# Hybrid state-space and attention transformer block with gated feed-forward network

A Trainium2 kernel in Tile, and a series of changes to it. Each change is traced through the code, then its result is given.

The kernel streams weight units of 1024 columns from `wall` through four `raw` slots, the last six through two `rawl` slots. It splits each unit into F32R `hi` and `lo` parts, and three matmuls per tile add hi·hi, hi·lo and lo·hi into PSUM. In `begin_unit` and `end_unit` it issues short vector operations from the list `dvq`, results waiting in `posts`, and one step of each generator in `running`, among them the forget gate, the state-space scan and one attention generator per head. The generators share five `bg` PSUM slots and the projections share three `mm` slots, while flags in `st` tell a generator when its inputs have been issued. Gating, output projection, a convolved feed-forward network and a closing norm follow, with pools opened and closed along the way.

## The inputs

The reference program's inputs, by name, type and shape:

~~~text
x: float32 [1, 256, 2048]
meta: float32 [16, 2048]
g_mix: float32 [1, 2048]
w_in: float32 [1, 2048, 8200]
b_f: float32 [1, 8]
lam_re: float32 [1, 64, 64]
lam_im: float32 [1, 64, 64]
log_dt: float32 [1, 64]
b_re: float32 [1, 64, 64, 16]
b_im: float32 [1, 64, 64, 16]
c_re: float32 [1, 64, 16, 64]
c_im: float32 [1, 64, 16, 64]
d_skip: float32 [1, 1024]
w_glu: float32 [1, 1024, 4096]
w_attn_o: float32 [1, 1024, 2048]
w_out: float32 [1, 2048, 2048]
g_ffn: float32 [1, 2048]
w_up: float32 [1, 2048, 11264]
conv_w: float32 [1, 3, 5632]
conv_b: float32 [1, 5632]
w_down: float32 [1, 5632, 2048]
g_final: float32 [2048]
~~~

## The kernel

This version passes the check below.

~~~python
import math
from collections import deque
import numpy as np
import concourse.bass as bass
import concourse.tile as tile
from concourse import mybir
F32 = mybir.dt.float32
F32R = mybir.dt.float32r
I32 = mybir.dt.int32
AF = mybir.ActivationFunctionType
ALU = mybir.AluOpType
PSUM = bass.MemoryType.PSUM
DRAM = bass.MemoryType.DRAM
P = 128
D = 2048
KT = D // P
L = 272
T0 = 14
NT = L - T0
NO = 256
H = 8
QB = 86
QN = 3
S_T = 32
NJ = L // 2
J0 = T0 // 2
NY = NJ - J0
DFF = 5632
FT = DFF // P
EPS = 1e-6
UNIT = 1024
C_GMIX, C_GFFN, C_CW, C_CB, C_DSK, C_LR, C_LI, C_LDT, C_BF, N_PRM = 0, 16, 32, 164, 208, 216, 248, 280, 312, 313
K_ID, K_M16, K_GL, K_SEL, K_ONE, N_CST = 0, 128, 256, 258, 266, 394
U_B = 16
U_GB = U_B + 48
U_AO = U_GB + 32
U_GA = U_AO + 16
U_GLU = U_GA + 32
U_OUT = U_GLU + 32
U_UP = U_OUT + 32
U_DN = U_UP + 4 * FT
N_UNITS = U_DN + 2 * FT
def hybrid_block(tc, hT, wall, wf, prm, cst, bc, gfin, out):
    nc = tc.nc
    V, A, G, PE = nc.vector, nc.scalar, nc.gpsimd, nc.tensor
    pools = {}
    def open_pool(key, **kw):
        cm = tc.tile_pool(name=key, **kw)
        pools[key] = (cm, cm.__enter__())
        return pools[key][1]
    def close_pool(key):
        pools.pop(key)[0].__exit__(None, None, None)
    sched = tc.manual_schedule()
    sched.__enter__()
    const = open_pool("const", bufs=1)
    dram = open_pool("dram", bufs=1, space=DRAM)
    wpool = open_pool("wpool", bufs=1)
    apool = open_pool("apool", bufs=1, side="right")
    LOAD_AHEAD, CAST_AHEAD = 6, 2
    raws, his, los = {}, {}, {}
    dvq = deque()
    popped = [0]
    running = []
    st = {}
    def dv(n=1):
        for _ in range(n):
            if dvq:
                popped[0] += 1
                dvq.popleft()()
    def load(i, parts=1):
        if i >= N_UNITS or i in raws:
            return
        raws[i] = wpool.tile([P, UNIT], F32, tag="raw", name=f"raw{i}", bufs=4)
        n = UNIT // parts
        for c in range(parts):
            nc.sync.dma_start(raws[i][:, c * n:(c + 1) * n], wall[i][:, c * n:(c + 1) * n])
    def cast(i, parts=1):
        if i >= N_UNITS:
            return
        w = raws.pop(i)
        hi = wpool.tile([P, UNIT], F32R, tag="hi", name=f"hi{i}", bufs=3)
        lo = wpool.tile([P, UNIT], F32R, tag="lo", name=f"lo{i}", bufs=3)
        if parts == 1:
            A.copy(hi, w)
        cuts = [0, 344, 688, UNIT] if dvq else [0, UNIT]
        if parts > 1:
            cuts = list(range(0, UNIT + 1, UNIT // parts))
        for a, b in zip(cuts, cuts[1:]):
            if parts > 1:
                A.copy(hi[:, a:b], w[:, a:b])
            V.tensor_sub(lo[:, a:b], w[:, a:b], hi[:, a:b].bitcast(F32))
            dv()
        his[i], los[i] = hi, lo
    csb = const.tile([P, N_CST], F32, name="csb")
    psb = const.tile([P, N_PRM], F32, name="psb")
    ident = csb[:, K_ID:K_ID + P]
    glm = csb[:, K_GL:K_GL + 2]
    ones = csb[:, K_ONE:K_ONE + P]
    hgH = apool.tile([P, KT, L], F32R, name="hgH")
    hgL = apool.tile([P, KT, L], F32R, name="hgL")
    rstd = const.tile([P, L], F32, name="rstd")
    ssq = const.tile([P, L], F32, name="ssq")
    def newton_rsqrt(dst, src, pool, n, tag, emit=lambda f: f()):
        p = dst.shape[0]
        x, nh, t = (pool.tile([p, n], F32, name=tag + c) for c in "xht")
        bi = pool.tile([p, n], I32, name=tag + "i")
        emit(lambda: V.tensor_scalar(x, src, 1.0 / D, EPS, ALU.mult, ALU.add))
        emit(lambda: V.tensor_single_scalar(bi, x.bitcast(I32), 1, ALU.logical_shift_right))
        emit(lambda: V.tensor_scalar(nh, x, -0.5, None, ALU.mult))
        emit(lambda: V.tensor_scalar(dst.bitcast(I32), bi, -1.0, 1597463007.0, ALU.mult, ALU.add))
        for _ in range(3):
            emit(lambda: V.tensor_mul(t, dst, dst))
            emit(lambda: V.tensor_mul(t, t, nh))
            emit(lambda: V.scalar_tensor_tensor(dst, t, 1.5, dst, ALU.add, ALU.mult))
    mix = open_pool("mix", bufs=1)
    agH = mix.tile([P, H, NT], F32R, name="agH")
    agL = mix.tile([P, H, NT], F32R, name="agL")
    gb = mix.tile([P, KT, NT], F32, name="gb")
    fq = mix.tile([QB, QN, H], F32, name="fq")
    nF_d = dram.tile([H, L], F32, name="nF_d")
    ssm = open_pool("ssm", bufs=1)
    u = ssm.tile([P, 8, 2, NJ], F32, name="u")
    acoef = ssm.tile([P, 4, S_T], F32, name="acoef")
    Bc = ssm.tile([P, 2, S_T, 2, 16], F32, name="Bc")
    Cc = ssm.tile([P, 2, S_T, 2, 16], F32, name="Cc")
    K0 = ssm.tile([P, 8, P], F32, name="K0")
    qp = open_pool("qkv", bufs=1, side="right")
    fgp = open_pool("fgp", bufs=1, side="right")
    pro = open_pool("pro", bufs=1, side="right")
    h = pro.tile([P, KT, L], F32, name="h")
    wfs = pro.tile([P, KT, 32], F32, name="wfs")
    bcs = pro.tile([P, 4, S_T, 16], F32, name="bcs")
    cp = open_pool("coef", bufs=1, side="right")
    nc.scalar.dma_start(psb, prm)
    nc.sync.dma_start(h[:, 0:1, :], hT[:, 0:1, :])
    load(0, 4)
    nc.sync.dma_start(h[:, 1:2, :], hT[:, 1:2, :])
    load(1)
    nc.sync.dma_start(h[:, 2:5, :], hT[:, 2:5, :])
    load(2)
    nc.sync.dma_start(h[:, 5:10, :], hT[:, 5:10, :])
    load(3)
    nc.sync.dma_start(h[:, 10:16, :], hT[:, 10:16, :])
    def hg_prep(kt):
        if kt >= KT:
            return
        g = psb[:, C_GMIX + kt:C_GMIX + kt + 1]
        A.activation(hgH[:, kt, :], h[:, kt, :], AF.Copy, scale=g)
        V.scalar_tensor_tensor(hgL[:, kt, :], h[:, kt, :], g, hgH[:, kt, :].bitcast(F32),
                               ALU.mult, ALU.subtract)
        sq = pro.tile([P, L], F32, tag="sq", name=f"sq{kt}", bufs=2)
        A.activation(sq if kt else ssq, h[:, kt, :], AF.Square)
        if kt:
            V.tensor_add(ssq, ssq, sq)
    class Coef:
        def __init__(self, pool, p, n, tag):
            self.pool, self.p, self.n, self.tag, self.k, self.spare = pool, p, n, tag, 0, []
        def new(self):
            if self.spare:
                return self.spare.pop()
            self.k += 1
            return self.pool.tile([self.p, self.n], F32, name=f"{self.tag}{self.k}")
        def free(self, *ts):
            self.spare.extend(ts)
        def ts(self, x, s1, o1, s2=None, o2=None, dst=None):
            r = self.new() if dst is None else dst
            if s2 is None:
                dvq.append(lambda: V.tensor_scalar(r, x, s1, None, o1))
            else:
                dvq.append(lambda: V.tensor_scalar(r, x, s1, s2, o1, o2))
            return r
        def tt(self, x, y, op, dst=None):
            r = self.new() if dst is None else dst
            dvq.append(lambda: V.tensor_tensor(r, x, y, op))
            return r
        def stt(self, x, s, o1, y, o2, dst=None):
            r = self.new() if dst is None else dst
            dvq.append(lambda: V.scalar_tensor_tensor(r, x, s, y, o1, o2))
            return r
        def recip(self, x):
            dvq.append(lambda: V.reciprocal(x, x))
        def horner(self, x, cs):
            q = self.ts(x, cs[0], ALU.mult)
            for c in cs[1:]:
                self.stt(q, c, ALU.add, x, ALU.mult, dst=q)
            return q
        def exp_parts(self, x):
            magic = 12582912.0 + 127.0
            x = self.ts(x, -87.0, ALU.max, 88.0, ALU.min)
            t = self.ts(x, 1.4426950408889634, ALU.mult, magic, ALU.add)
            k = self.ts(t, -magic, ALU.add)
            r = self.stt(k, -0.693359375, ALU.mult, x, ALU.add, dst=x)
            self.stt(k, 2.12194440e-4, ALU.mult, r, ALU.add, dst=r)
            self.free(k)
            em1 = self.horner(r, [1.0 / math.factorial(n) for n in range(8, 0, -1)])
            self.free(r)
            dvq.append(lambda: V.tensor_single_scalar(t.bitcast(I32), t.bitcast(I32), 23, ALU.logical_shift_left))
            return t, em1
        def exp(self, x):
            pw, em1 = self.exp_parts(x)
            self.free(pw)
            return self.stt(em1, 1.0, ALU.add, pw, ALU.mult, dst=em1)
    def queue_coefs():
        c = Coef(cp, P, S_T, "cf")
        lr, li = psb[:, C_LR:C_LR + S_T], psb[:, C_LI:C_LI + S_T]
        rd = c.tt(lr, lr, ALU.mult)
        l2 = c.tt(li, li, ALU.mult)
        c.tt(rd, l2, ALU.add, dst=rd)
        c.recip(rd)
        dt = c.exp(psb[:, C_LDT:C_LDT + S_T])
        pw, em1 = c.exp_parts(c.tt(lr, dt, ALU.mult, dst=l2))
        mm1 = c.tt(pw, em1, ALU.mult, dst=em1)
        c.stt(pw, -1.0, ALU.add, mm1, ALU.add, dst=mm1)
        phi = c.stt(li, 0.5, ALU.mult, dt, ALU.mult, dst=dt)
        t = c.ts(phi, 1.0 / math.pi, ALU.mult, 12582912.0, ALU.add, dst=pw)
        c.ts(t, -12582912.0, ALU.add, dst=t)
        for part in (3.140625, 9.67502593994140625e-4, 1.509957990978376432e-7):
            c.stt(t, -part, ALU.mult, phi, ALU.add, dst=phi)
        s2 = c.tt(phi, phi, ALU.mult, dst=t)
        q = c.horner(s2, [(-1.0) ** n / math.factorial(2 * n + 1) for n in range(7, 0, -1)])
        sn = c.stt(q, 1.0, ALU.add, phi, ALU.mult, dst=phi)
        c.free(q)
        q = c.horner(s2, [(-1.0) ** n / math.factorial(2 * n) for n in range(8, 0, -1)])
        cs_sn = c.stt(q, 1.0, ALU.add, sn, ALU.mult, dst=q)
        cm1 = c.stt(sn, -2.0, ALU.mult, sn, ALU.mult, dst=sn)
        mag = c.ts(mm1, 1.0, ALU.add, dst=s2)
        nr = c.tt(mag, cm1, ALU.mult, dst=cm1)
        c.tt(nr, mm1, ALU.add, dst=nr)
        aim = c.stt(cs_sn, 2.0, ALU.mult, mag, ALU.mult, dst=cs_sn)
        are = c.ts(nr, 1.0, ALU.add, dst=mm1)
        a2r, a2i = acoef[:, 0, :], acoef[:, 3, :]
        w = c.tt(aim, aim, ALU.mult, dst=mag)
        c.tt(are, are, ALU.mult, dst=a2r)
        c.tt(a2r, w, ALU.subtract, dst=a2r)
        c.ts(a2r, 1.0, ALU.mult, dst=acoef[:, 1, :])
        c.stt(are, 2.0, ALU.mult, aim, ALU.mult, dst=a2i)
        c.ts(a2i, -1.0, ALU.mult, dst=acoef[:, 2, :])
        zr = c.tt(nr, lr, ALU.mult)
        c.tt(aim, li, ALU.mult, dst=w)
        c.tt(zr, w, ALU.add, dst=zr)
        c.tt(zr, rd, ALU.mult, dst=zr)
        zi = c.tt(aim, lr, ALU.mult)
        c.tt(nr, li, ALU.mult, dst=w)
        c.tt(zi, w, ALU.subtract, dst=zi)
        c.tt(zi, rd, ALU.mult, dst=zi)
        c.tt(zr, are, ALU.mult, dst=rd)
        c.tt(zi, aim, ALU.mult, dst=w)
        ar = c.tt(rd, w, ALU.subtract, dst=rd)
        c.tt(zr, aim, ALU.mult, dst=w)
        ai = c.tt(zi, are, ALU.mult)
        c.tt(ai, w, ALU.add, dst=ai)
        def cmul(e, tag, dre, dim, xr, xi, yr, yi, conj):
            ca = cp.tile([P, S_T, 16], F32, name="ca" + tag)
            cb = cp.tile([P, S_T, 16], F32, name="cb" + tag)
            q = dvq.append if e is V else (lambda f: f())
            xr, xi = (x.unsqueeze(2).broadcast_to([P, S_T, 16]) for x in (xr, xi))
            q(lambda: e.tensor_tensor(ca, yr, xr, ALU.mult))
            q(lambda: e.tensor_tensor(cb, yi, xi, ALU.mult))
            q(lambda: e.tensor_tensor(dre, ca, cb, ALU.add if conj else ALU.subtract))
            q(lambda: e.tensor_tensor(ca, yi, xr, ALU.mult))
            q(lambda: e.tensor_tensor(cb, yr, xi, ALU.mult))
            q(lambda: e.tensor_tensor(dim, ca, cb, ALU.subtract if conj else ALU.add))
        G.tensor_copy(Cc[:, 0, :, 1, :], bcs[:, 2])
        G.tensor_scalar(Cc[:, 1, :, 1, :], bcs[:, 3], -1.0, None, ALU.mult)
        dvq.append(lambda: cmul(G, "c", Cc[:, 0, :, 0, :], Cc[:, 1, :, 0, :], are, aim,
                                Cc[:, 0, :, 1, :], Cc[:, 1, :, 1, :], True))
        dvq.append(lambda: cmul(G, "a", Bc[:, 0, :, 0, :], Bc[:, 1, :, 0, :], ar, ai, bcs[:, 0], bcs[:, 1], False))
        cmul(V, "b", Bc[:, 0, :, 1, :], Bc[:, 1, :, 1, :], zr, zi, bcs[:, 0], bcs[:, 1], False)
        dvq.append(lambda: st.update(coef=True))
    def bg_step(fine=False):
        for g in list(running):
            if fine and g is not st.get("fine"):
                continue
            try:
                next(g)
            except StopIteration:
                running.remove(g)
    def force(flag):
        while flag not in st:
            dv(2)
            bg_step()
    def forget_gen():
        pf = st["bg"].tile([P, 512], F32, tag="bg", name="pf")
        for r in range(4):
            for j in range(4):
                kt = 4 * r + j
                PE.matmul(pf[32 * j:32 * j + 32, :L], wfs[:, kt, :], h[:, kt, :], start=r == 0, stop=r == 3)
        fsb = fgp.tile([P, L], F32, name="fsb")
        A.copy(fsb, pf[:, :L])
        st["h_free"] = True
        yield
        pf2 = st["bg"].tile([P, 512], F32, tag="bg", name="pf2")
        PE.matmul(pf2[:H, :L], csb[:, K_SEL:K_SEL + H], fsb, start=True, stop=True)
        A.copy(fsb[:H], pf2[:H, :L])
        yield
        c = Coef(fgp, H, L, "fg")
        x = c.tt(fsb[:H], rstd[:H], ALU.mult)
        c.ts(x, psb[:H, C_BF:C_BF + 1], ALU.add, dst=x)
        na = c.stt(x, -1.0, ALU.mult, x, ALU.min)
        e = c.exp(na)
        s = c.ts(e, 2.0, ALU.add, dst=na)
        c.recip(s)
        c.tt(s, e, ALU.mult, dst=s)
        c.free(e)
        s2 = c.tt(s, s, ALU.mult)
        q = c.horner(s2, [1.0 / n for n in range(15, 1, -2)])
        c.stt(q, 1.0, ALU.add, s, ALU.mult, dst=q)
        c.ts(x, 0.0, ALU.min, dst=x)
        c.stt(q, -2.0, ALU.mult, x, ALU.add, dst=x)
        on, F = s, s2
        dvq.append(lambda: V.memset(on, 1.0))
        dvq.append(lambda: V.tensor_tensor_scan(F, on, x, 0.0, ALU.mult, ALU.add))
        nF = c.ts(F, -1.0, ALU.mult, dst=q)
        dvq.append(lambda: nc.sync.dma_start(nF_d, nF))
        dvq.append(lambda: st.update(F=True))
        while "F" not in st:
            yield
        yield
        pt = st["bg"].tile([P, 512], F32, tag="bg", name="pft")
        for i in range(QN):
            PE.transpose(pt[:QB, i * H:(i + 1) * H], F[:, T0 + QB * i:T0 + QB * (i + 1)], ident[:H, :H])
        yield
        A.copy(fq.rearrange("p i h -> p (i h)"), pt[:QB, :QN * H])
        close_pool("fgp")
        st["at"] = open_pool("at", bufs=1, side="right")
        st["forget"] = True
    def attn_gen(hh, q, k, v):
        while "forget" not in st:
            yield
        at, bg = st["at"], st["bg"]
        LK = [T0 + QB * (i + 1) for i in range(QN)]
        CH = [(0, LK[0]), (LK[0], LK[1]), (LK[1], LK[2])]
        fk = at.tile([QB, L], F32, tag="fk", name=f"fk{hh}", bufs=2)
        nc.sync.dma_start(fk, nF_d[hh:hh + 1, :].broadcast_to([QB, L]))
        sa = bg.tile([P, 512], F32, tag="bg", name=f"sa{hh}")
        sb = bg.tile([P, 512], F32, tag="bg", name=f"sb{hh}")
        sc = [sa[:QB, :LK[0]], sa[:QB, LK[0]:LK[0] + LK[1]], sb[:QB, :LK[2]]]
        for i in range(QN):
            PE.matmul(sc[i], q[:, QB * i:QB * (i + 1)], k[:, :LK[i]], start=True, stop=True)
        t = at.tile([QB, QN, L], F32, tag="t", name=f"t{hh}")
        for i in range(QN):
            A.activation(t[:, i, :LK[i]], sc[i], AF.Identity, bias=fq[:, i, hh:hh + 1])
        for i in range(QN):
            diag = t[:, i, LK[i] - QB:LK[i]]
            G.affine_select(diag, diag, pattern=[[-1, QB]], compare_op=ALU.is_ge, fill=-1e30,
                            base=0, channel_multiplier=1)
        pv = bg.tile([P, 512], F32, tag="bg", name=f"pv{hh}")
        for c, (a, b) in enumerate(CH):
            PE.transpose(pv[:b - a, c * P:(c + 1) * P], v[:, a:b], ident)
        st["S", hh] = True
        yield
        vT = at.tile([P, QN, P], F32, tag="vT", name=f"vT{hh}")
        n0 = CH[0][1]
        A.copy(vT[:n0, 0, :], pv[:n0, :P])
        A.copy(vT[:QB, 1:3, :].rearrange("p c d -> p (c d)"), pv[:QB, P:3 * P])
        nm = at.tile([QB, QN], F32, tag="nm", name=f"nm{hh}")
        rs = at.tile([QB, QN], F32, tag="rs", name=f"rs{hh}")
        pr = at.tile([QB, QN, L], F32, tag="pr", name=f"pr{hh}")
        for i in range(QN):
            V.tensor_tensor_reduce(out=t[:, i, :LK[i]], in0=t[:, i, :LK[i]], in1=fk[:, :LK[i]], scale=-1.0,
                                   scalar=3.0e38, op0=ALU.add, op1=ALU.min, accum_out=nm[:, i:i + 1])
            dv()
        for i in range(QN):
            A.activation(pr[:, i, :LK[i]], t[:, i, :LK[i]], AF.Exp, scale=-1.0, bias=nm[:, i:i + 1],
                         accum_out=rs[:, i:i + 1])
        yield
        V.reciprocal(rs, rs)
        dv()
        yield
        for i in range(QN):
            A.activation(pr[:, i, :LK[i]], pr[:, i, :LK[i]], AF.Copy, scale=rs[:, i:i + 1])
        yield
        pa = bg.tile([P, 512], F32, tag="bg", name=f"pa{hh}")
        pb = bg.tile([P, 512], F32, tag="bg", name=f"pb{hh}")
        dst = [pa[:, 0:NT], pb[:, 0:2 * QB], pb[:, 2 * QB:NT]]
        for c, (a, b) in enumerate(CH):
            for i in range(c, QN):
                PE.transpose(dst[c][:b - a, (i - c) * QB:(i - c + 1) * QB], pr[:, i, a:b], ident[:QB, :QB])
        pT = at.tile([P, 2, NT], F32, tag="pT", name=f"pT{hh}")
        A.copy(pT[:n0, 0, :], pa[:n0, :NT])
        A.copy(pT[:QB, 1, :], pb[:QB, :NT])
        yield
        po = bg.tile([P, 512], F32, tag="bg", name=f"po{hh}")
        PE.matmul(po[:, 0:NT], vT[:n0, 0, :], pT[:n0, 0, :], start=True, stop=False)
        PE.matmul(po[:, QB:NT], vT[:QB, 1, :], pT[:QB, 1, 0:2 * QB], start=False, stop=False)
        PE.matmul(po[:, 2 * QB:NT], vT[:QB, 2, :], pT[:QB, 1, 2 * QB:NT], start=False, stop=True)
        yield
        A.copy(agH[:, hh, :], po[:, :NT])
        V.tensor_sub(agL[:, hh, :], po[:, :NT], agH[:, hh, :].bitcast(F32))
        dv()
        st["attn", hh] = True
    def ssm_gen():
        while "coef" not in st or "h_free" not in st or "u" not in st:
            yield
        close_pool("coef")
        close_pool("pro")
        st["hp"] = open_pool("hp", bufs=1)
        up = open_pool("ssmu", bufs=1)
        u2 = up.tile([P, 16, NJ], F32, name="u2")
        u2v = u2.rearrange("p (mt pl) j -> p mt pl j", pl=2)
        for s4 in range(4):
            for ph in range(2):
                r = 64 * (s4 % 2) + 32 * ph
                nc.sync.dma_start(u2v[r:r + 32, :, s4 // 2, :], u[32 * s4:32 * s4 + 32, :, ph, :])
        st["fine"] = sg
        Hs = st["hp"].tile([P, 2, S_T, NJ + 1], F32, name="Hs")
        G.memset(Hs[:, :, :, 0], 0.0)
        yield
        bds, bts, pes = {}, {}, {}
        for t in range(16 + 3):
            if 0 <= t - 3 < 16:
                pr = t - 3
                for s2, pe_ in enumerate(pes[pr]):
                    A.copy(Hs[:, :, 2 * pr + s2, 1:], pe_[:, :2 * NJ].rearrange("p (r j) -> p r j", r=2))
                r = 64 * (pr % 2)
                V.tensor_mul(K0[r:r + 64, pr // 2, :].rearrange("p (a b) -> p a b", a=4),
                             pes[pr][0][r:r + 64, 2 * NJ:2 * NJ + 32].unsqueeze(1).broadcast_to([64, 4, 32]),
                             csb[r:r + 64, K_M16:K_M16 + P].rearrange("p (a b) -> p a b", a=4))
                dv()
                del pes[pr]
            if t < 16:
                bds[t] = up.tile([P, 2, 4, 2, 16], F32, tag="bd", name=f"bd{t}", bufs=3)
                for ri in range(2):
                    src = Bc[:, ri, 2 * t:2 * t + 2].rearrange("p s h c -> p (s h) c")
                    G.tensor_mul(bds[t][:, ri], src.unsqueeze(2).broadcast_to([P, 4, 2, 16]),
                                 glm.unsqueeze(1).unsqueeze(3).broadcast_to([P, 4, 2, 16]))
            if 0 <= t - 1 < 16:
                pt = st["bg"].tile([P, 512], F32, tag="bg", name=f"bt{t}")
                for ri in range(2):
                    PE.transpose(pt[:, ri * P:(ri + 1) * P], bds[t - 1][:, ri].rearrange("p a g c -> p (a g c)"), ident)
                bts[t - 1] = up.tile([P, 2, P], F32, tag="btS", name=f"btS{t}", bufs=2)
                A.copy(bts[t - 1].rearrange("p r n -> p (r n)"), pt[:, :2 * P])
            if 0 <= t - 2 < 16:
                pr = t - 2
                bt, bd = bts.pop(pr), bds.pop(pr)
                pes[pr] = []
                for s2 in range(2):
                    pe_ = st["bg"].tile([P, 512], F32, tag="bg", name=f"pe{t}_{s2}")
                    pes[pr].append(pe_)
                    rows = slice(64 * s2, 64 * s2 + 64)
                    for ri in range(2):
                        PE.matmul(pe_[:, ri * NJ:(ri + 1) * NJ], bt[rows, ri, :], u2[rows, pr, :], start=True, stop=True)
                for s2 in range(2):
                    s = 2 * pr + s2
                    r = 32 * (s % 4)
                    for ri in range(2):
                        rhs = Cc[:, ri, s, 1, :].unsqueeze(1).broadcast_to([P, 2, 16])
                        PE.matmul(pes[pr][0][r:r + 32, 2 * NJ:2 * NJ + 32],
                                  bd[:, ri, 2 * s2 + 1].rearrange("p g c -> p (g c)"), rhs,
                                  start=ri == 0, stop=ri == 1)
            yield
        close_pool("ssmu")
        sp = open_pool("scan", bufs=1)
        def step(j):
            pq = {}
            def g1():
                pq["p"] = sp.tile([P, 4, S_T], F32, tag="sp", name=f"sp{j}", bufs=2)
                V.tensor_mul(pq["p"][:, 0:2], Hs[:, :, :, j], acoef[:, 0:2])
                V.tensor_mul(pq["p"][:, 2:4], Hs[:, 1::-1, :, j], acoef[:, 2:4])
            def g2():
                pq["q"] = sp.tile([P, 2, S_T], F32, tag="sq", name=f"sq_{j}", bufs=2)
                V.tensor_add(pq["q"], pq["p"][:, 0:2], pq["p"][:, 2:4])
            def g3():
                V.tensor_add(Hs[:, :, :, j + 1], Hs[:, :, :, j + 1], pq["q"])
            return [g1, g2, g3]
        st["fine"] = None
        st["scan"] = True
        for j in range(1, NJ):
            dvq.extend(step(j))
        while dvq or "ao" not in st:
            yield
        del st["scan"]
        yield
        cts, pys, ys = {}, {}, {}
        for t in range(8 + 4):
            if t < 8:
                cts[t] = sp.tile([P, 2, 8, 2, 16], F32, tag="ct", name=f"ct{t}", bufs=2)
                for ri in range(2):
                    src = Cc[:, ri, 4 * t:4 * t + 4].rearrange("p s h c -> p (s h) c")
                    G.tensor_mul(cts[t][:, ri], src.unsqueeze(2).broadcast_to([P, 8, 2, 16]),
                                 glm.unsqueeze(1).unsqueeze(3).broadcast_to([P, 8, 2, 16]))
            if 0 <= t - 1 < 8:
                mt = t - 1
                ct = cts.pop(mt)
                py = st["bg"].tile([P, 512], F32, tag="bg", name=f"py{mt}")
                PE.matmul(py[:, 0:NY], K0[:, mt, :], u[:, mt, 0, J0:], start=True, stop=False)
                for ph in range(2):
                    for ri in range(2):
                        for s4 in range(4):
                            PE.matmul(py[32 * s4:32 * s4 + 32, ph * NY:(ph + 1) * NY],
                                      ct[:, ri, 2 * s4 + ph].rearrange("p g c -> p (g c)"),
                                      Hs[:, ri, 4 * mt + s4, J0 + ph:NJ + ph], start=ri == 0 and ph == 1, stop=ri == 1)
                pys[mt] = py
            if 0 <= t - 2 < 8:
                mt = t - 2
                y = sp.tile([P, 2, NY], F32, tag="y", name=f"y{mt}", bufs=3)
                V.scalar_tensor_tensor(y, u[:, mt, :, J0:], psb[:, C_DSK + mt:C_DSK + mt + 1],
                                       pys.pop(mt)[:, :NT].rearrange("p (h j) -> p h j", h=2), ALU.mult, ALU.add)
                w = sp.tile([P, 2, NY], F32, tag="w", name=f"w{mt}", bufs=3)
                A.activation(w, y, AF.Square)
                ys[mt] = (y, w)
            if 0 <= t - 3 < 8:
                mt = t - 3
                y, w = ys[mt]
                V.tensor_scalar(w, w, 0.044715, 1.0, ALU.mult, ALU.add)
                V.tensor_mul(w, w, y)
                A.activation(w, w, AF.Sigmoid, scale=2.0 * math.sqrt(2.0 / math.pi))
            if 0 <= t - 4 < 8:
                mt = t - 4
                y, w = ys.pop(mt)
                V.tensor_mul(w, w, y)
                A.copy(agH[:, mt, :].rearrange("p (j h) -> p h j", h=2), w)
                V.tensor_sub(agL[:, mt, :].rearrange("p (j h) -> p h j", h=2), w,
                             agH[:, mt, :].rearrange("p (j h) -> p h j", h=2).bitcast(F32))
            yield
        close_pool("scan")
        close_pool("hp")
        st["ssm"] = True
    posts = deque()
    cur = [0]
    def rate(i):
        if "scan" in st:
            return -(-len(dvq) // max(1, U_GLU - 16 - i))
        return 7
    def begin_unit():
        i = cur[0]
        popped[0] = 0
        cast(i + CAST_AHEAD)
        load(i + LOAD_AHEAD)
        while posts and "rstd" in st:
            posts.popleft()()
            dv()
        n = rate(i)
        while dvq and popped[0] < n:
            dv()
        return his.pop(i), los.pop(i)
    def end_unit(post=None):
        bg_step()
        if post is not None:
            posts.append(post)
        cur[0] += 1
    def tile_mm(ps, xH, xL, kts, cols):
        n = cols.stop - cols.start
        for k0 in range(0, kts, 8):
            hi, lo = begin_unit()
            for kk in range(8):
                k = k0 + kk
                w = slice(kk * P, (kk + 1) * P)
                PE.matmul(ps[:, :n], hi[:, w], xH[:, k, cols], start=k == 0, stop=False)
                PE.matmul(ps[:, :n], hi[:, w], xL[:, k, cols], start=False, stop=False)
                PE.matmul(ps[:, :n], lo[:, w], xH[:, k, cols], start=False, stop=k == kts - 1)
                if kk == 3:
                    bg_step(True)
            if k0 + 8 < kts:
                end_unit()
    def mm_bank(name):
        return st["mm"].tile([P, 512], F32, tag="mm", name=name)
    psA = open_pool("psA", bufs=1, space=PSUM)
    pu = [psA.tile([P, 512], F32, name=f"pu{m}") for m in range(8)]
    hg_prep(0)
    cast(0, 4)
    load(4)
    hg_prep(1)
    cast(1)
    load(5)
    for kt in range(KT):
        hg_prep(kt + 2)
        if kt == 1:
            nc.scalar.dma_start(wfs, wf)
            nc.scalar.dma_start(csb, cst)
            nc.scalar.dma_start(bcs, bc)
            gm = psb[:, C_GMIX:C_GMIX + KT].unsqueeze(2).broadcast_to([P, KT, 32])
            queue_coefs()
        if kt == 6:
            dvq.appendleft(lambda: V.tensor_mul(wfs, wfs, gm))
        hi, lo = begin_unit()
        for m in range(8):
            w = slice(m * P, (m + 1) * P)
            PE.matmul(pu[m][:, :L], hi[:, w], hgH[:, kt, :], start=kt == 0, stop=False)
            PE.matmul(pu[m][:, :L], hi[:, w], hgL[:, kt, :], start=False, stop=False)
            PE.matmul(pu[m][:, :L], lo[:, w], hgH[:, kt, :], start=False, stop=kt == KT - 1)
        end_unit()
    half = L // 2
    for m in range(2):
        PE.matmul(pu[m][:, L:L + half], ones, ssq[:, m * half:(m + 1) * half], start=True, stop=True)
    ss2 = pro.tile([P, L], F32, name="ss2")
    for m in range(2):
        A.copy(ss2[:, m * half:(m + 1) * half], pu[m][:, L:L + half])
    for m in range(8):
        A.copy(u[:, m].rearrange("p h j -> p j h"), pu[m][:, :L].rearrange("p (j h) -> p j h", h=2))
    ops = []
    newton_rsqrt(rstd, ss2, pro, L, "nr", ops.append)
    ops.append(lambda: st.update(rstd=True))
    for m in range(8):
        um = u[:, m].rearrange("p h j -> p j h")
        ops.append(lambda um=um: V.tensor_mul(um, um, rstd.rearrange("p (j h) -> p j h", h=2)))
    ops.append(lambda: st.update(u=True))
    dvq.extendleft(reversed(ops))
    close_pool("psA")
    st["mm"] = open_pool("mm", bufs=3, space=PSUM, reuse_waits="tile")
    st["bg"] = open_pool("bg", bufs=5, space=PSUM, reuse_waits="tile")
    sg = ssm_gen()
    running.extend([forget_gen(), sg])
    def evac_scaled(dst, ps, cols, scale=None):
        def f():
            n = cols.stop - cols.start
            if scale is None:
                V.tensor_mul(dst, ps[:, :n], rstd[:, cols])
            else:
                V.scalar_tensor_tensor(dst, ps[:, :n], scale, rstd[:, cols], ALU.mult, ALU.mult)
        return f
    everything, tail = slice(0, L), slice(T0, L)
    for hh in range(H):
        if hh >= 2:
            force(("S", hh - 2))
        k = qp.tile([P, L], F32, tag="k", name=f"k{hh}", bufs=2)
        v = qp.tile([P, L], F32, tag="v", name=f"v{hh}", bufs=2)
        q = qp.tile([P, NT], F32, tag="q", name=f"q{hh}", bufs=2)
        for dst, cols, scale, nm in ((k, everything, None, "k"), (v, everything, None, "v"),
                                     (q, tail, P ** -0.5, "q")):
            ps = mm_bank(f"ps_{nm}{hh}")
            tile_mm(ps, hgH, hgL, KT, cols)
            end_unit(evac_scaled(dst, ps, cols, scale))
        running.append(attn_gen(hh, q, k, v))
    for m in range(KT):
        ps = mm_bank(f"ps_gb{m}")
        tile_mm(ps, hgH, hgL, KT, tail)
        end_unit(evac_scaled(gb[:, m, :], ps, tail))
    force(("attn", H - 1))
    close_pool("at")
    close_pool("qkv")
    ga_p = open_pool("ga_p", bufs=1, side="right")
    ga = ga_p.tile([P, KT, NT], F32, name="ga")
    for m in range(KT):
        A.activation(gb[:, m, :], gb[:, m, :], AF.Sigmoid)
        ps = mm_bank(f"ps_ao{m}")
        tile_mm(ps, agH, agL, H, slice(0, NT))
        def f(m=m, ps=ps):
            V.tensor_mul(gb[:, m, :], ps[:, :NT], gb[:, m, :])
        end_unit(f)
    st["ao"] = True
    for m in range(KT):
        ps = mm_bank(f"ps_ga{m}")
        tile_mm(ps, hgH, hgL, KT, tail)
        end_unit(evac_scaled(ga[:, m, :], ps, tail))
    force("ssm")
    ep = open_pool("ep", bufs=2)
    for m in range(KT):
        psa = mm_bank(f"ps_ya{m}")
        tile_mm(psa, agH, agL, H, slice(0, NT))
        def fa(m=m):
            A.activation(ga[:, m, :], ga[:, m, :], AF.Sigmoid)
        end_unit(fa)
        psb_ = mm_bank(f"ps_yb{m}")
        tile_mm(psb_, agH, agL, H, slice(0, NT))
        def fb(m=m, psa=psa, psb_=psb_):
            s = ep.tile([P, NT], F32, tag="s", name=f"s{m}")
            A.activation(s, psb_[:, :NT], AF.Sigmoid)
            V.tensor_mul(ga[:, m, :], psa[:, :NT], ga[:, m, :])
            V.tensor_mul(s, s, ga[:, m, :])
            V.tensor_add(s, s, gb[:, m, :])
            A.copy(hgH[:, m, :NT], s)
            V.tensor_sub(hgL[:, m, :NT], s, hgH[:, m, :NT].bitcast(F32))
        end_unit(fb)
    while posts:
        posts.popleft()()
    close_pool("ep")
    close_pool("ssm")
    close_pool("mix")
    close_pool("ga_p")
    fpool = open_pool("fpool", bufs=1)
    h2T = fpool.tile([P, 2, D], F32, name="h2T")
    mid = fpool.tile([P, FT, NO], F32, name="mid")
    gfb = fpool.tile([P, D], F32, name="gfb")
    nc.sync.dma_start(gfb, gfin.broadcast_to([P, D]))
    xpool = open_pool("xpool", bufs=1)
    h2H = xpool.tile([P, KT, NT], F32R, name="h2H")
    h2L = xpool.tile([P, KT, NT], F32R, name="h2L")
    hrs = {}
    def load_h(m):
        if m < KT:
            hrs[m] = xpool.tile([P, NT], F32, tag="hr", name=f"hr{m}", bufs=4)
            nc.sync.dma_start(hrs[m], hT[:, m, T0:])
    load_h(0)
    load_h(1)
    def transpose_gen(m, h2):
        pt = st["bg"].tile([P, 512], F32, tag="bg", name=f"ht{m}")
        yield
        for tt in range(2):
            PE.transpose(pt[:, tt * P:(tt + 1) * P], h2[:, 2 + tt * P:2 + (tt + 1) * P], ident)
        yield
        A.copy(h2T[:, :, m * P:(m + 1) * P], pt[:, :2 * P].rearrange("p (a b) -> p a b", a=2))
    for m in range(KT):
        load_h(m + 2)
        ps = mm_bank(f"ps_o{m}")
        tile_mm(ps, hgH, hgL, KT, slice(0, NT))
        def f(m=m, ps=ps):
            g = psb[:, C_GFFN + m:C_GFFN + m + 1]
            h2 = xpool.tile([P, NT], F32, tag="h2", name=f"h2_{m}", bufs=3)
            V.tensor_add(h2, ps[:, :NT], hrs.pop(m))
            A.activation(h2H[:, m, :], h2, AF.Copy, scale=g)
            V.scalar_tensor_tensor(h2L[:, m, :], h2, g, h2H[:, m, :].bitcast(F32), ALU.mult, ALU.subtract)
            if m:
                sq = xpool.tile([P, NT], F32, tag="sq", name=f"sq2_{m}", bufs=2)
                A.activation(sq, h2, AF.Square)
                V.tensor_add(ssq[:, :NT], ssq[:, :NT], sq)
            else:
                A.activation(ssq[:, :NT], h2, AF.Square)
            running.append(transpose_gen(m, h2))
        end_unit(f)
    while posts:
        posts.popleft()()
    close_pool("apool")
    def norm_gen():
        pn = st["bg"].tile([P, 512], F32, tag="bg", name="pn")
        PE.matmul(pn[:, :NT], ones, ssq[:, :NT], start=True, stop=True)
        st.pop("rstd")
        yield
        newton_rsqrt(rstd[:, :NT], pn[:, :NT], xpool, NT, "n2", dvq.append)
        dvq.append(lambda: st.update(rstd=True))
    mids = {}
    def mid_prep(k):
        if k < FT:
            mH = fpool.tile([P, NO], F32R, tag="mH", name=f"mH{k}", bufs=3)
            mL = fpool.tile([P, NO], F32R, tag="mL", name=f"mL{k}", bufs=3)
            A.copy(mH, mid[:, k, :])
            V.tensor_sub(mL, mid[:, k, :], mH.bitcast(F32))
            mids[k] = (mH, mL)
    for j in range(FT):
        if j == 0:
            running.append(norm_gen())
        if j == FT - 1:
            mid_prep(0)
            mid_prep(1)
        psg = mm_bank(f"ps_g{j}")
        tile_mm(psg, h2H, h2L, KT, slice(0, NT))
        gs = xpool.tile([P, NT], F32, tag="gs", name=f"gs{j}", bufs=2)
        c0 = xpool.tile([P, NO], F32, tag="c0", name=f"c0_{j}", bufs=2)
        def fg_(j=j, psg=psg, gs=gs, c0=c0):
            cw = [psb[:, C_CW + t * FT + j:C_CW + t * FT + j + 1] for t in range(3)]
            V.tensor_mul(gs, psg[:, :NT], rstd[:, :NT])
            A.activation(c0, gs[:, 0:NO], AF.Identity, scale=cw[0], bias=psb[:, C_CB + j:C_CB + j + 1])
            V.scalar_tensor_tensor(c0, gs[:, 1:NO + 1], cw[1], c0, ALU.mult, ALU.add)
            V.scalar_tensor_tensor(c0, gs[:, 2:NO + 2], cw[2], c0, ALU.mult, ALU.add)
            A.activation(c0, c0, AF.Silu)
        end_unit(fg_)
        psu = mm_bank(f"ps_u{j}")
        tile_mm(psu, h2H, h2L, KT, slice(2, NT))
        def fu(j=j, psu=psu, c0=c0):
            V.tensor_mul(mid[:, j, :], psu[:, :NO], rstd[:, 2:NT])
            V.tensor_mul(mid[:, j, :], mid[:, j, :], c0)
        end_unit(fu)
    while posts:
        posts.popleft()()
    close_pool("bg")
    close_pool("mm")
    close_pool("xpool")
    yp = open_pool("yp", bufs=1)
    psO = open_pool("psO", bufs=1, space=PSUM, reuse_waits="tile")
    po = [[None] * 4 for _ in range(2)]
    for nb in (3, 2, 1, 0):
        for tt in range(2):
            po[tt][nb] = psO.tile([P, 512], F32, name=f"po{tt}_{nb}")
    R = 3
    first_late = N_UNITS - 2 * R
    late = {}
    def cast_late(i):
        w = yp.tile([P, UNIT], F32, tag="rawl", name=f"rawl{i}", bufs=2)
        nc.sync.dma_start(w, wall[i])
        hi = yp.tile([P, UNIT], F32R, name=f"hl{i}")
        lo = yp.tile([P, UNIT], F32R, name=f"ll{i}")
        A.copy(hi, w)
        V.tensor_sub(lo, w, hi.bitcast(F32))
        late[i] = hi, lo
    def down(o, k, t, hi, lo, c, last):
        mH, mL = mids[k]
        PE.matmul(o, mH[:, t], hi[:, c], start=k == 0, stop=False)
        PE.matmul(o, mH[:, t], lo[:, c], start=False, stop=False)
        PE.matmul(o, mL[:, t], hi[:, c], start=False, stop=last)
    tok = [slice(tt * P, (tt + 1) * P) for tt in range(2)]
    nxt = first_late
    for k in range(FT - R):
        mid_prep(k + 2)
        for half in range(2):
            i = cur[0]
            if i + CAST_AHEAD < first_late:
                cast(i + CAST_AHEAD)
            if i + LOAD_AHEAD < first_late:
                load(i + LOAD_AHEAD)
            if i >= first_late - 14 and (first_late - 1 - i) % 2 == 0 and nxt < N_UNITS:
                cast_late(nxt)
                nxt += 1
            while posts:
                posts.popleft()()
            hi, lo = his.pop(i), los.pop(i)
            for tt in range(2):
                for nb in range(2):
                    down(po[tt][2 * half + nb], k, tok[tt], hi, lo, slice(nb * 512, (nb + 1) * 512), False)
            end_unit()
        del mids[k]
    for k in range(FT - R + 2, FT):
        mid_prep(k)
    while nxt < N_UNITS:
        cast_late(nxt)
        nxt += 1
    for tt in range(2):
        sums = yp.tile([P, 4], F32, name=f"sums{tt}")
        tot = yp.tile([P, 1], F32, name=f"tot{tt}")
        r3 = yp.tile([P, 1], F32, name=f"r3{tt}")
        for nb in range(4):
            c = slice(nb * 512, (nb + 1) * 512)
            ch = slice((nb % 2) * 512, (nb % 2) * 512 + 512)
            for k in range(FT - R, FT):
                hi, lo = late[first_late + 2 * (k - FT + R) + nb // 2]
                down(po[tt][nb], k, tok[tt], hi, lo, ch, k == FT - 1)
            h3 = h2T[:, tt, c]
            V.tensor_add(h3, po[tt][nb], h3)
            sq = yp.tile([P, 512], F32, tag="sqf", name=f"sqf{tt}{nb}", bufs=2)
            A.activation(sq, h3, AF.Square, accum_out=sums[:, nb:nb + 1])
            V.tensor_mul(h3, h3, gfb[:, c])
        V.tensor_reduce(tot, sums, mybir.AxisListType.X, ALU.add)
        newton_rsqrt(r3, tot, yp, 1, f"n3{tt}")
        for nb in range(4):
            c = slice(nb * 512, (nb + 1) * 512)
            if nb % 2 == 0:
                V.tensor_scalar(h2T[:, tt, c], h2T[:, tt, c], r3, None, ALU.mult)
            else:
                A.activation(h2T[:, tt, c], h2T[:, tt, c], AF.Copy, scale=r3)
            nc.sync.dma_start(out[tok[tt], c], h2T[:, tt, c])
    for key in reversed(list(pools)):
        close_pool(key)
    sched.__exit__(None, None, None)
def _units(w):
    k, m = w.shape
    t = w.reshape(k // 1024, 8, P, m // P, P)
    return t.transpose(3, 0, 2, 1, 4).reshape(-1, P, UNIT)
def _cols(v):
    return np.asarray(v).reshape(-1, P).T
def _states(a):
    a = np.asarray(a)
    a = a.reshape((S_T, P) + a.shape[2:])
    return np.moveaxis(a, 0, 1)
def layout(x, meta, g_mix, w_in, b_f, lam_re, lam_im, log_dt, b_re, b_im, c_re, c_im, d_skip,
           w_glu, w_attn_o, w_out, g_ffn, w_up, conv_w, conv_b, w_down, g_final):
    f = np.float32
    hcat = np.concatenate([np.asarray(meta), np.asarray(x)[0]], axis=0)
    hT = np.ascontiguousarray(hcat.T.reshape(KT, P, L).transpose(1, 0, 2))
    w_in = np.asarray(w_in)[0]
    q, k, v, wf, wu, wga, wgb = np.split(w_in, [1024, 2048, 3072, 3080, 4104, 6152], axis=1)
    kvq = np.concatenate([w.reshape(D, H, 1, P) for w in (k, v, q)], axis=2).reshape(D, 3 * 1024)
    glu = np.asarray(w_glu)[0].reshape(1024, 2, KT, P).transpose(0, 2, 1, 3).reshape(1024, 2 * D)
    up = np.asarray(w_up)[0].reshape(D, 2, FT, P).transpose(0, 2, 1, 3).reshape(D, 2 * DFF)
    wall = np.concatenate([wu.reshape(KT, P, UNIT), _units(kvq), _units(wgb), _units(np.asarray(w_attn_o)[0]),
                           _units(wga), _units(glu), _units(np.asarray(w_out)[0]), _units(up),
                           np.asarray(w_down)[0].reshape(FT, P, 2, UNIT).transpose(0, 2, 1, 3).reshape(-1, P, UNIT)])
    wfp = np.zeros((P, KT, 32), f)
    wfp[:, :, :H] = wf.reshape(KT, P, H).transpose(1, 0, 2)
    bf = np.zeros((P, 1), f)
    bf[:H, 0] = np.asarray(b_f)[0]
    ldt = np.repeat(np.asarray(log_dt)[0][:, None], 64, axis=1)
    cw = np.asarray(conv_w)[0].reshape(3, FT, P).transpose(2, 0, 1).reshape(P, 3 * FT)
    prm = np.concatenate([_cols(np.asarray(g_mix)[0]), _cols(np.asarray(g_ffn)[0]), cw, _cols(np.asarray(conv_b)[0]),
                          _cols(np.asarray(d_skip)[0]), _states(np.asarray(lam_re)[0]), _states(np.asarray(lam_im)[0]),
                          _states(ldt), bf], axis=1)
    r = np.arange(P)
    cst = np.zeros((P, N_CST), f)
    cst[:, K_ID:K_ID + P] = np.eye(P)
    cst[:, K_M16:K_M16 + P] = r[:, None] // 16 == r[None, :] // 16
    cst[:, K_GL:K_GL + 2] = r[:, None] // 64 == np.arange(2)[None, :]
    cst[:, K_SEL:K_SEL + H] = r[:, None] % 32 == np.arange(H)[None, :]
    cst[:, K_ONE:K_ONE + P] = 1.0
    bc = np.stack([_states(np.asarray(b_re)[0]), _states(np.asarray(b_im)[0]),
                   _states(np.asarray(c_re)[0].transpose(0, 2, 1)), _states(np.asarray(c_im)[0].transpose(0, 2, 1))], axis=1)
    return {"hT": hT, "wall": wall, "wf": wfp, "prm": prm, "cst": cst, "bc": bc,
            "gfin": np.asarray(g_final).reshape(1, D)}
_INS = ["hT", "wall", "wf", "prm", "cst", "bc", "gfin"]
def kernel(**inputs):
    import concourse.bacc as _bacc
    from concourse.bass_utils import run_bass_kernel_spmd as _run
    arrs = layout(**inputs)
    nc = _bacc.Bacc("TRN2", target_bir_lowering=False, num_devices=1)
    arrays, args = {}, []
    for name in _INS:
        a = np.ascontiguousarray(arrs[name])
        arrays[f"in_{name}_dram"] = a
        args.append(nc.dram_tensor(f"in_{name}_dram", a.shape, mybir.dt.from_np(a.dtype), kind="ExternalInput").ap())
    o = nc.dram_tensor("out_0_dram", (NO, D), F32, kind="ExternalOutput").ap()
    with tile.TileContext(nc) as tc:
        hybrid_block(tc, *args, o)
    r = _run(nc, [arrays], core_ids=[0])
    return r.results[0]["out_0_dram"].reshape(1, NO, D)
~~~

## The check

Each version is built for the chip and then run in the instruction-level simulator with its race detector on. The run must end, and the outputs must be finite and agree with the reference within bounds. A version can fail by a data race (a PSUM bank conflict among them), a semaphore race, a deadlock, NaN or inf, wrong values, a read of memory that it has not written, or a refusal by the build. The simulator fills memory that was never written with NaN and refuses most reads of bytes that still belong to an earlier tile. Tile gives a tile its slot at its first write; tiles of one tag take their slots in the order in which the code first writes them, while other ready work may be reordered; a deadlock over slots is found when the kernel is built.

## Change 1, to the kernel above

~~~diff
--- before.py
+++ after.py
@@ -764,9 +764,14 @@
     R = 3
     first_late = N_UNITS - 2 * R
     late = {}
+    lraw = {}
+    def load_late(i):
+        if i < N_UNITS:
+            lraw[i] = yp.tile([P, UNIT], F32, tag="rawl", name=f"rawl{i}", bufs=2)
+            nc.sync.dma_start(lraw[i], wall[i])
     def cast_late(i):
-        w = yp.tile([P, UNIT], F32, tag="rawl", name=f"rawl{i}", bufs=2)
-        nc.sync.dma_start(w, wall[i])
+        load_late(i + 1)
+        w = lraw.pop(i)
         hi = yp.tile([P, UNIT], F32R, name=f"hl{i}")
         lo = yp.tile([P, UNIT], F32R, name=f"ll{i}")
         A.copy(hi, w)
@@ -779,6 +784,7 @@
         PE.matmul(o, mL[:, t], hi[:, c], start=False, stop=last)
     tok = [slice(tt * P, (tt + 1) * P) for tt in range(2)]
     nxt = first_late
+    load_late(nxt)
     for k in range(FT - R):
         mid_prep(k + 2)
         for half in range(2):
@@ -803,30 +809,48 @@
     while nxt < N_UNITS:
         cast_late(nxt)
         nxt += 1
-    for tt in range(2):
-        sums = yp.tile([P, 4], F32, name=f"sums{tt}")
+    def finish_block(tt, nb, o, c, k):
+        h3 = h2T[:, tt, c]
+        V.tensor_add(h3, o, h3)
+        n = c.stop - c.start
+        sq = yp.tile([P, 512], F32, tag="sqf", name=f"sqf{tt}{k}", bufs=2)
+        A.activation(sq[:, :n], h3, AF.Square, accum_out=sums[tt][:, k:k + 1])
+        V.tensor_mul(h3g[tt][:, c], h3, gfb[:, c])
+    def finish_norm(tt):
         tot = yp.tile([P, 1], F32, name=f"tot{tt}")
         r3 = yp.tile([P, 1], F32, name=f"r3{tt}")
+        ops = [lambda: V.tensor_reduce(tot, sums[tt], mybir.AxisListType.X, ALU.add)]
+        newton_rsqrt(r3, tot, yp, 1, f"n3{tt}", ops.append)
         for nb in range(4):
             c = slice(nb * 512, (nb + 1) * 512)
-            ch = slice((nb % 2) * 512, (nb % 2) * 512 + 512)
+            e = nc.sync if nb % 2 else nc.scalar
+            def f(c=c, nb=nb):
+                if nb % 2:
+                    V.tensor_scalar(h3g[tt][:, c], h3g[tt][:, c], r3, None, ALU.mult)
+                else:
+                    A.activation(h3g[tt][:, c], h3g[tt][:, c], AF.Copy, scale=r3)
+                nc.sync.dma_start(out[tok[tt], c], h3g[tt][:, c])
+            ops.append(f)
+        return ops
+    sums = [yp.tile([P, 5], F32, name=f"sums{tt}") for tt in range(2)]
+    h3g = [yp.tile([P, D], F32, name=f"h3g{tt}") for tt in range(2)]
+    later = []
+    for tt in range(2):
+        V.memset(sums[tt], 0.0)
+        blocks = [(nb, 0, 512) for nb in range(4)]
+        for k_, (nb, a, b) in enumerate(blocks):
+            c = slice(nb * 512 + a, nb * 512 + b)
+            ch = slice((nb % 2) * 512 + a, (nb % 2) * 512 + b)
             for k in range(FT - R, FT):
                 hi, lo = late[first_late + 2 * (k - FT + R) + nb // 2]
-                down(po[tt][nb], k, tok[tt], hi, lo, ch, k == FT - 1)
-            h3 = h2T[:, tt, c]
-            V.tensor_add(h3, po[tt][nb], h3)
-            sq = yp.tile([P, 512], F32, tag="sqf", name=f"sqf{tt}{nb}", bufs=2)
-            A.activation(sq, h3, AF.Square, accum_out=sums[:, nb:nb + 1])
-            V.tensor_mul(h3, h3, gfb[:, c])
-        V.tensor_reduce(tot, sums, mybir.AxisListType.X, ALU.add)
-        newton_rsqrt(r3, tot, yp, 1, f"n3{tt}")
-        for nb in range(4):
-            c = slice(nb * 512, (nb + 1) * 512)
-            if nb % 2 == 0:
-                V.tensor_scalar(h2T[:, tt, c], h2T[:, tt, c], r3, None, ALU.mult)
-            else:
-                A.activation(h2T[:, tt, c], h2T[:, tt, c], AF.Copy, scale=r3)
-            nc.sync.dma_start(out[tok[tt], c], h2T[:, tt, c])
+                down(po[tt][nb][:, a:b], k, tok[tt], hi, lo, ch, k == FT - 1)
+            finish_block(tt, nb, po[tt][nb][:, a:b], c, k_)
+            for _ in range(5):
+                if later:
+                    later.pop(0)()
+        later = finish_norm(tt)
+    for f in later:
+        f()
     for key in reversed(list(pools)):
         close_pool(key)
     sched.__exit__(None, None, None)
~~~

The change loads each late weight unit one step ahead and rebuilds the closing norm around finish_block, finish_norm, h3g and a list of deferred operations. Two things are to be checked: whether the two rawl slots admit load_late(i + 1) before cast_late(i) reads its own tile, and whether every operation in later for the first token block is issued before finish_norm(1) replaces the list.

`rawl` has `bufs=2`, and the late units are the six from `first_late` to `N_UNITS - 1`. `load_late(nxt)` fills one slot before the loop. `cast_late(i)` starts with `load_late(i + 1)`: one slot holds unit i, and the other is fresh at the first call and afterwards held unit i - 1, whose readers, `A.copy(hi, w)` and `V.tensor_sub(lo, w, hi.bitcast(F32))`, were issued in the preceding `cast_late`. The new load waits only for earlier instructions, and the slot of unit i is next asked for by `load_late(i + 2)`, behind the reads of unit i. The last call passes `N_UNITS` and loads nothing.

`finish_norm` returns one reduction, 13 entries of `newton_rsqrt` (4 plus 3 times 3) and four `f`, 18 in all. In the second trip four blocks pop up to five each, 20 places, so the list is empty when `later = finish_norm(tt)` replaces it. The closing `for f in later:` issues the other 18. Each closure keeps the `tt` of its own call, `h3g[tt]` is one tile per token block, and four columns of `sums[tt]` plus a zeroed fifth are issued before the reduction.

Verdict: it passes the check.

Result: the version passed the check.

## Change 2, to the kernel above

~~~diff
--- before.py
+++ after.py
@@ -521,7 +521,7 @@
     def rate(i):
         if "scan" in st:
             return -(-len(dvq) // max(1, U_GLU - 16 - i))
-        return 7
+        return 4 if i < 2 * U_B else 6
     def begin_unit():
         i = cur[0]
         popped[0] = 0
~~~

The change lowers the number of dvq operations issued per unit outside the scan from 7 to 4 before unit 32 and 6 from unit 32 on. Two things are to be checked: whether the post that writes q1 is issued before attn_gen for head 1 issues its score matmuls, and whether ssm_gen closes coef and pro before forget_gen closes fgp.

`queue_coefs` and the `wfs` product put 96 entries in `dvq`; units 1 to 15 issue 60. The norm puts 23 before the other 36, `forget_gen` adds 37, and units 16 to 27 issue 48. `force(("S", hh - 2))` before unit 28 then loops until `forget` is set. The post for q1 waits in `posts` for `begin_unit`, so head 1's score matmuls inside `force` precede q1's write.

The flag `coef` stands 37 entries ahead of `F`, so `coef` and `pro` close before `fgp`.

One `bg_step` sets `forget` and runs the first stage of heads 0 and 1. With `bufs=1`, head 1's Identity activations into `t` wait for head 0's `t`, whose last readers are head 0's Exp activations, issued by a later `bg_step` on the same scalar engine, whose instructions `tc.manual_schedule()` keeps in the order written. Neither can start. Scalar reads at or behind this point hold the five `bg` slots against head 1's `pv`, and the four `raw` slots. The build settles slots, so this is met before any value.

Verdict: it deadlocks.

Result: the version deadlocked.

~~~text
DeadlockException: Deadlock detected!
Tile raw34_1760 (needed by I-1761, InstDMACopy from kernel.py::76) is waiting for a slot of tag 'raw' of pool 'wpool' (bufs=4); all of that tag's slots are held by raw30_1176, raw31_1213, raw32_1250, raw33_1287.
Tile t1_1735 (needed by I-1736, InstActivation from kernel.py::342) is waiting for a slot of tag 't' of pool 'at' (bufs=1); all of that tag's slots are held by t0_1711.
Tile pv1_1748 (needed by I-1749, InstMatmult from kernel.py::349) is waiting for a slot of tag 'bg' of pool 'bg' (bufs=5); all of that tag's slots are held by pe15_0_1694, pe15_1_1697, pv0_1724, sa1_1730, sb1_1731.
If the tiles on a line above must be live at the same time, raise bufs= for their tag or give some of them another tag.
  line 888, in kernel: with tile.TileContext(nc) as tc:
~~~

## Change 3, to the kernel above

~~~diff
--- before.py
+++ after.py
@@ -521,7 +521,7 @@
     def rate(i):
         if "scan" in st:
             return -(-len(dvq) // max(1, U_GLU - 16 - i))
-        return 7
+        return 4 if i < 2 * U_B else 6
     def begin_unit():
         i = cur[0]
         popped[0] = 0
@@ -557,6 +557,9 @@
         return st["mm"].tile([P, 512], F32, tag="mm", name=name)
     psA = open_pool("psA", bufs=1, space=PSUM)
     pu = [psA.tile([P, 512], F32, name=f"pu{m}") for m in range(8)]
+    warm = const.tile([P, 1], F32, name="warm")
+    V.memset(warm, 0.0)
+    A.activation(warm, warm, AF.Square)
     hg_prep(0)
     cast(0, 4)
     load(4)
~~~

The change lowers the per-unit dvq rate from 7 to 4 or 6 and adds a one-column tile, warm, that is zeroed and squared before the first hg_prep. Two things are to be checked: whether warm has its place in const and is zeroed before the Square reads it, and whether the post that writes q1 is issued before attn_gen for head 1 reads q1.

`warm` is one fp32 column of `const`, a pool closed only by the last loop over `pools`. `V.memset(warm, 0.0)` writes it, the scalar Square reads it, and the tracked dependency on `warm` orders the two, so this place holds.

`dvq` gets 96 entries from `queue_coefs` and the `wfs` product, and units 1 to 15 issue 60. To the other 36 come 23 from the norm and 37 from `forget_gen`; units 16 to 27, at 4 each, issue 48. `force(("S", hh - 2))` before unit 28 loops until `forget` is set, while q1's post waits in `posts` for `begin_unit`. Head 1's score matmuls precede q1's write.

The build meets a circle of slots before any value. The `bg_step` that sets `forget` runs both heads' first stages. Head 1's Identity activations need the one `t` slot. Head 0's Exp activations must free it, but they are issued later on the scalar engine, whose instructions `tc.manual_schedule()` keeps in the order written. Scalar reads at or behind that point keep all five `bg` slots from head 1's `pv`.

Verdict: it deadlocks.

Result: the version deadlocked.

~~~text
DeadlockException: Deadlock detected!
Tile raw34_1763 (needed by I-1764, InstDMACopy from kernel.py::76) is waiting for a slot of tag 'raw' of pool 'wpool' (bufs=4); all of that tag's slots are held by raw30_1179, raw31_1216, raw32_1253, raw33_1290.
Tile t1_1738 (needed by I-1739, InstActivation from kernel.py::342) is waiting for a slot of tag 't' of pool 'at' (bufs=1); all of that tag's slots are held by t0_1714.
Tile pv1_1751 (needed by I-1752, InstMatmult from kernel.py::349) is waiting for a slot of tag 'bg' of pool 'bg' (bufs=5); all of that tag's slots are held by pe15_0_1697, pe15_1_1700, pv0_1727, sa1_1733, sb1_1734.
If the tiles on a line above must be live at the same time, raise bufs= for their tag or give some of them another tag.
  line 891, in kernel: with tile.TileContext(nc) as tc:
~~~

## Change 4, on top of change 1

~~~diff
--- before.py
+++ after.py
@@ -87,7 +87,7 @@
             cuts = list(range(0, UNIT + 1, UNIT // parts))
         for a, b in zip(cuts, cuts[1:]):
             if parts > 1:
-                A.copy(hi[:, a:b], w[:, a:b])
+                V.tensor_copy(hi[:, a:b], w[:, a:b])
             V.tensor_sub(lo[:, a:b], w[:, a:b], hi[:, a:b].bitcast(F32))
             dv()
         his[i], los[i] = hi, lo
@@ -148,6 +148,9 @@
         A.activation(hgH[:, kt, :], h[:, kt, :], AF.Copy, scale=g)
         V.scalar_tensor_tensor(hgL[:, kt, :], h[:, kt, :], g, hgH[:, kt, :].bitcast(F32),
                                ALU.mult, ALU.subtract)
+    def hg_square(kt):
+        if kt >= KT:
+            return
         sq = pro.tile([P, L], F32, tag="sq", name=f"sq{kt}", bufs=2)
         A.activation(sq if kt else ssq, h[:, kt, :], AF.Square)
         if kt:
@@ -521,7 +524,7 @@
     def rate(i):
         if "scan" in st:
             return -(-len(dvq) // max(1, U_GLU - 16 - i))
-        return 7
+        return 4 if i < 2 * U_B else 6
     def begin_unit():
         i = cur[0]
         popped[0] = 0
@@ -557,14 +560,20 @@
         return st["mm"].tile([P, 512], F32, tag="mm", name=name)
     psA = open_pool("psA", bufs=1, space=PSUM)
     pu = [psA.tile([P, 512], F32, name=f"pu{m}") for m in range(8)]
+    warm = const.tile([P, 1], F32, name="warm")
+    V.memset(warm, 0.0)
+    A.activation(warm, warm, AF.Square)
     hg_prep(0)
     cast(0, 4)
     load(4)
     hg_prep(1)
     cast(1)
     load(5)
+    hg_square(0)
+    hg_square(1)
     for kt in range(KT):
         hg_prep(kt + 2)
+        hg_square(kt + 2)
         if kt == 1:
             nc.scalar.dma_start(wfs, wf)
             nc.scalar.dma_start(csb, cst)
@@ -838,6 +847,8 @@
     for tt in range(2):
         V.memset(sums[tt], 0.0)
         blocks = [(nb, 0, 512) for nb in range(4)]
+        if tt:
+            blocks[3:] = [(3, 0, 256), (3, 256, 512)]
         for k_, (nb, a, b) in enumerate(blocks):
             c = slice(nb * 512 + a, nb * 512 + b)
             ch = slice((nb % 2) * 512 + a, (nb % 2) * 512 + b)
~~~

The change moves the partial hi copies to V, splits hg_square from hg_prep, lowers the dvq rate, adds warm, and halves the last output block. Two things are to be checked: whether the post that writes q1 is issued before attn_gen for head 1 reads q1, and whether the hg_square calls put every slice of h into ssq before the matmuls with ones.

`dvq` gets 96 entries from `queue_coefs` and the `wfs` product; units 1 to 15 issue 60. With 36 left, 23 from the norm and 37 from `forget_gen`, units 16 to 27 issue 48 of 96. `force(("S", hh - 2))` before unit 28 loops until `forget` is set, and q1's post waits in `posts`. Head 1's score matmuls precede q1's write.

`hg_square(0)`, `hg_square(1)` and `hg_square(kt + 2)` cover slices 0 to 15, the first writing `ssq` and the others adding, all before the matmuls with `ones`. This place holds.

The `bg_step` that sets `forget` runs both heads' first stages. Head 1's Identity activations wait for the one `t` slot; head 0's Exp activations, which free it, come later on the same in-order scalar queue. Head 1's `pv` and the next `raw` load wait for scalar reads at or behind that point. Scheduling stops here, before any value and before the last block, whose halves add into one bank with `start=False`.

Verdict: it deadlocks.

Result: the version deadlocked.

~~~text
DeadlockException: Deadlock detected!
Tile raw34_1763 (needed by I-1764, InstDMACopy from kernel.py::76) is waiting for a slot of tag 'raw' of pool 'wpool' (bufs=4); all of that tag's slots are held by raw30_1179, raw31_1216, raw32_1253, raw33_1290.
Tile t1_1738 (needed by I-1739, InstActivation from kernel.py::345) is waiting for a slot of tag 't' of pool 'at' (bufs=1); all of that tag's slots are held by t0_1714.
Tile pv1_1751 (needed by I-1752, InstMatmult from kernel.py::352) is waiting for a slot of tag 'bg' of pool 'bg' (bufs=5); all of that tag's slots are held by pe15_0_1697, pe15_1_1700, pv0_1727, sa1_1733, sb1_1734.
If the tiles on a line above must be live at the same time, raise bufs= for their tag or give some of them another tag.
  line 923, in kernel: with tile.TileContext(nc) as tc:
~~~

## Change 5, on top of change 1

~~~diff
--- before.py
+++ after.py
@@ -148,6 +148,9 @@
         A.activation(hgH[:, kt, :], h[:, kt, :], AF.Copy, scale=g)
         V.scalar_tensor_tensor(hgL[:, kt, :], h[:, kt, :], g, hgH[:, kt, :].bitcast(F32),
                                ALU.mult, ALU.subtract)
+    def hg_square(kt):
+        if kt >= KT:
+            return
         sq = pro.tile([P, L], F32, tag="sq", name=f"sq{kt}", bufs=2)
         A.activation(sq if kt else ssq, h[:, kt, :], AF.Square)
         if kt:
@@ -764,14 +767,9 @@
     R = 3
     first_late = N_UNITS - 2 * R
     late = {}
-    lraw = {}
-    def load_late(i):
-        if i < N_UNITS:
-            lraw[i] = yp.tile([P, UNIT], F32, tag="rawl", name=f"rawl{i}", bufs=2)
-            nc.sync.dma_start(lraw[i], wall[i])
     def cast_late(i):
-        load_late(i + 1)
-        w = lraw.pop(i)
+        w = yp.tile([P, UNIT], F32, tag="rawl", name=f"rawl{i}", bufs=2)
+        nc.sync.dma_start(w, wall[i])
         hi = yp.tile([P, UNIT], F32R, name=f"hl{i}")
         lo = yp.tile([P, UNIT], F32R, name=f"ll{i}")
         A.copy(hi, w)
@@ -784,7 +782,6 @@
         PE.matmul(o, mL[:, t], hi[:, c], start=False, stop=last)
     tok = [slice(tt * P, (tt + 1) * P) for tt in range(2)]
     nxt = first_late
-    load_late(nxt)
     for k in range(FT - R):
         mid_prep(k + 2)
         for half in range(2):
@@ -838,6 +835,8 @@
     for tt in range(2):
         V.memset(sums[tt], 0.0)
         blocks = [(nb, 0, 512) for nb in range(4)]
+        if tt:
+            blocks[3:] = [(3, 0, 256), (3, 256, 512)]
         for k_, (nb, a, b) in enumerate(blocks):
             c = slice(nb * 512 + a, nb * 512 + b)
             ch = slice((nb % 2) * 512 + a, (nb % 2) * 512 + b)
~~~

The change places the squaring half of hg_prep under hg_square, returns the late weight loads to cast_late, and halves the last output block of the second token block. Two things are to be checked: whether ssq holds the squares of all KT slices of h before the matmuls with ones read it, and whether the five blocks fill separate columns of sums[1] before its reduction.

`hg_prep` now ends with the write of `hgL`. The lines `A.activation(sq if kt else ssq, h[:, kt, :], AF.Square)` and `V.tensor_add(ssq, ssq, sq)` form the body of `hg_square`, a name that stands only at its `def`. The calls around the unit loop are `hg_prep(0)`, `hg_prep(1)` and `hg_prep(kt + 2)`. None of the 16 slices reaches `ssq`, yet after unit 15 the two matmuls with `ones` read all its 272 columns, memory that was never written.

For the second token block `k_` runs 0 to 4, `sums[1]` has five columns, and all five sums are issued before `finish_norm(tt)`. That place holds.

The halves share the bank of `po[1][3]`: the first sets `stop=True` at `k == FT - 1`, and the second then adds with `start=False`. The chip still adds, because the Trainium skill's PSUM page says that `last_mm` has no observable effect. These matmuls come at the end of the kernel, so the read of `ssq` is met first.

Verdict: it reads memory that it has not written, or goes out of bounds.

Result: the version read memory that it had not written, or went out of bounds.

~~~text
RuntimeError: Attempt to read data for sbuf tensor ssq_73 (id: 11) accessed memory that's uninitialized
~~~
